# A change to a kernel

A Trainium2 kernel in raw Bass. Each change is traced through the code before it is run; then its result is given, and at the end why.

## The inputs

From the reference program:

~~~python
D_MODEL = 1024
BATCH = 1
SEQ = 512
DEPTH = 2
CHUNK = 64
N_EVEN = (DEPTH + 1) // 2
N_ODD = DEPTH // 2
GLA_HEADS = 4
GLA_DK = 64
GLA_DV = 128
GLA_GATE_RANK = 16
GLA_TAU = 16.0
SWA_Q_HEADS = 8
SWA_KV_HEADS = 2
SWA_HEAD_DIM = 64
SWA_WINDOW = 128
SWA_WINDOW_CHUNKS = SWA_WINDOW // CHUNK
ROPE_THETA = 10000.0
GDN_HEADS = 8
GDN_DK = 128
GDN_DV = 128
CONV_K = 4
CONV_CH = 2 * GDN_HEADS * GDN_DK + GDN_HEADS * GDN_DV
D_FF = ((8 * D_MODEL + 3 * 256 - 1) // (3 * 256)) * 256
ALPHA = (2 * DEPTH) ** 0.25
BETA_INIT = (8 * DEPTH) ** -0.25
LN_EPS = 1e-5
RMS_EPS = 1e-6
EVEN_WIDTHS = (GLA_HEADS * GLA_DK, GLA_HEADS * GLA_DK, GLA_HEADS * GLA_DV, GLA_GATE_RANK,
               GLA_HEADS * GLA_DV, SWA_Q_HEADS * SWA_HEAD_DIM, SWA_KV_HEADS * SWA_HEAD_DIM,
               SWA_KV_HEADS * SWA_HEAD_DIM)
EVEN_IN = sum(EVEN_WIDTHS)
EVEN_MIX = GLA_HEADS * GLA_DV + SWA_Q_HEADS * SWA_HEAD_DIM
ODD_WIDTHS = (CONV_CH, GDN_HEADS, GDN_HEADS, GDN_HEADS * GDN_DV)
def setup_inputs(seed: int = 0) -> dict:
    key = jax.random.key(seed)
    ks = jax.random.split(key, 24)
    f32 = jnp.float32
    nrm = lambda kk, shape, scale: jax.random.normal(kk, shape, f32) * scale
    dt0 = jnp.exp(jax.random.uniform(ks[10], (N_ODD, GDN_HEADS), f32, math.log(1e-3), math.log(1e-1)))
    return {
        'x': nrm(ks[0], (BATCH, SEQ, D_MODEL), 1.0),
        'ev_w_in': nrm(ks[1], (N_EVEN, D_MODEL, EVEN_IN), D_MODEL ** -0.5),
        'ev_gla_w_a2': nrm(ks[2], (N_EVEN, GLA_GATE_RANK, GLA_HEADS * GLA_DK), GLA_GATE_RANK ** -0.5),
        'ev_gla_b_a': nrm(ks[3], (N_EVEN, GLA_HEADS * GLA_DK), 0.1),
        'ev_gla_norm_g': 1.0 + nrm(ks[4], (N_EVEN, GLA_HEADS * GLA_DV), 0.02),
        'ev_swa_sinks': nrm(ks[5], (N_EVEN, SWA_Q_HEADS), 1.0),
        'ev_w_out': nrm(ks[6], (N_EVEN, EVEN_MIX, D_MODEL), BETA_INIT * EVEN_MIX ** -0.5),
        'od_w_in': nrm(ks[7], (N_ODD, D_MODEL, ODD_IN), D_MODEL ** -0.5),
        'od_conv_w': nrm(ks[8], (N_ODD, CONV_K, CONV_CH), CONV_K ** -0.5),
        'od_a_log': jnp.log(jax.random.uniform(ks[9], (N_ODD, GDN_HEADS), f32, 1.0, 16.0)),
        'od_dt_bias': dt0 + jnp.log(-jnp.expm1(-dt0)),
        'od_norm_g': 1.0 + nrm(ks[11], (N_ODD, GDN_DV), 0.02),
        'od_w_out': nrm(ks[12], (N_ODD, ODD_MIX, D_MODEL), BETA_INIT * ODD_MIX ** -0.5),
        'ffn_w_gate': nrm(ks[13], (DEPTH, D_MODEL, D_FF), D_MODEL ** -0.5),
        'ffn_w_up': nrm(ks[14], (DEPTH, D_MODEL, D_FF), D_MODEL ** -0.5),
        'ffn_w_down': nrm(ks[15], (DEPTH, D_FF, D_MODEL), BETA_INIT * D_FF ** -0.5),
        'ln1_g': 1.0 + nrm(ks[16], (DEPTH, D_MODEL), 0.02),
        'ln1_b': nrm(ks[17], (DEPTH, D_MODEL), 0.02),
        'ln2_g': 1.0 + nrm(ks[18], (DEPTH, D_MODEL), 0.02),
        'ln2_b': nrm(ks[19], (DEPTH, D_MODEL), 0.02),
    }
def setup_inputs(seed=0):
    import zlib
    import numpy as np
    out = dict(_drawn_inputs(seed))
    spreads = {}
    factors = {'ev_gla_w_a2': 3.332,
     'ev_gla_b_a': 8.0,
     'ev_gla_norm_g': 8.0,
     'ev_swa_sinks': 8.0,
     'od_norm_g': 67.017}
    for name, (base, spread) in spreads.items():
        noise = np.random.default_rng([zlib.crc32(name.encode()), seed]).standard_normal(out[name].shape)
        drawn = base * np.exp(spread * noise) if base else spread * noise
        out[name] = jnp.asarray(drawn.astype(out[name].dtype))
    for name, factor in factors.items():
        out[name] = (out[name] * factor).astype(out[name].dtype)
    return out
~~~

## The kernel

This version passes the check below. Parts that the changes do not touch are left out, as marked.

~~~python
from contextlib import ExitStack
import numpy as np
import concourse.bass as bass
from concourse import mybir
F32 = mybir.dt.float32
F32R = mybir.dt.float32r
I32 = mybir.dt.int32
ALU = mybir.AluOpType
ACT = mybir.ActivationFunctionType
AX = mybir.AxisListType.X
P = 128
D = 1024
SEQ = 512
NT = SEQ // P
KD = D // P
CH = 64
NC = SEQ // CH
DFF = ((8 * D + 3 * 256 - 1) // (3 * 256)) * 256
KF = DFF // P
# ... lines 20 to 22 left out
GH, GDK, GDV, GRANK, TAU = 4, 64, 128, 16, 16.0
QH, KVH, HD = 8, 2, 64
# ... lines 25 to 34 left out
SQ0 = GR0 + GH * GDV
# ... lines 36 to 39 left out
WCOLS = 2048
LEVELS = (1, 2, 4, 8, 16, 32, 64)
QK_AFTER = 2
def shape_constants():
# ... lines 44 to 57 left out
    keep = np.broadcast_to((np.arange(SEQ) % CH != 0).astype(np.float32), (P, SEQ))
    return {
        "c_eye": np.eye(P, dtype=np.float32),
        "c_upto": upto,
        "c_odd": np.ascontiguousarray(np.concatenate([(neg_t == 0.0).astype(np.float32), neg_t, pos_l, levels], 1)),
        "c_rope": np.ascontiguousarray(rope),
        "c_keep": np.ascontiguousarray(keep),
    }
def weight_plan(A):
    blocks = []
    def add(name, w, k0, nk, c0, width):
        view = w[k0 * P:(k0 + nk) * P, c0:c0 + width].rearrange("(k p) n -> p k n", p=P)
        blocks.append((name, k0, nk, width, view))
    def add_tm(name, w, kt, c0, width):
        k0 = 0
        while k0 < kt:
            nk = (kt - k0) % 4 or 4
            add(name, w, k0, nk, c0, width)
            k0 += nk
    ev, od = A["ev_w_in"][0], A["od_w_in"][0]
    def ffn(layer):
        g, u, d = (A[n][layer] for n in ("ffn_w_gate", "ffn_w_up", "ffn_w_down"))
        for f in range(0, KF, 2):
            add(("gate", layer, f), g, 0, KD, f * P, 256)
# ... lines 82 to 89 stand in the diff
    add_tm(("gv",), ev, KD, GV0, 512)
    add_tm(("gr",), ev, KD, GR0, 512)
    for half in range(2):
        add_tm(("mix", 0, half), A["ev_w_out"][0], KD, half * 512, 512)
    ffn(0)
    for part, c0 in ((1, OK0), (0, OQ0), (2, OV0)):
        for n in range(0, KD, 2):
            add(("conv", part * KD + n), od, 0, KD, c0 + n * P, 256)
    for half in range(2):
        add_tm(("og", half), od, KD, OG0 + half * 512, 512)
    for half in range(2):
        add_tm(("mix", 1, half), A["od_w_out"][0], KD, half * 512, 512)
    ffn(1)
    return blocks
# ... lines 104 to 109 left out
FILLED = set(FILLERS.values()) | set(TAIL_FILLERS[0]) | set(TAIL_FILLERS[1])
OG_ORDER = [FILLERS[k] for k in sorted(FILLERS) if FILLERS[k][0] == "og"]
def unit_plan():
    u = []
    tiles = range(NT)
    def ln(i):
        u.extend(("xT", i, k) for k in range(KD))
    def ffn(layer):
        for f in range(0, KF, 2):
# ... lines 119 to 126 stand in the diff
    u += [("a2", 0), ("a2", 1)] + [("gv", t) for t in tiles]
    for t in tiles:
        u += [("score", t, 0), ("score", t, 1), ("kd", t), ("gr", t), ("gattn", t), ("gstate", t, 0), ("gout", t),
# ... lines 130 to 133 left out
    u += [("mix", 0, half, t) for half in range(2) for t in tiles if ("mix", 0, half, t) not in FILLED]
    ln(1)
    ffn(0)
    ln(2)
    for i, n in enumerate(CONV_ORDER):
# ... lines 139 to 147 left out
    for t in tiles:
# ... lines 149 to 164 left out
    u += [("mix", 1, half, t) for half in range(2) for t in tiles if ("mix", 1, half, t) not in FILLED]
    ln(3)
    ffn(1)
    return {key: i for i, key in enumerate(u)}
def trunk_kernel(nc, A, out):
    blocks = weight_plan(A)
    NB = len(blocks)
    unit = unit_plan()
    first_block = {}
    for b, blk in enumerate(blocks):
        first_block.setdefault(blk[0], b)
    ctx = ExitStack()
    with ctx:
        base = (nc.sbuf_base + 63) // 64 * 64
        here = [base]
        def sb(name, shape, dt=F32, at=None):
            size = (int(np.prod(shape[1:])) * 4 + 31) // 32 * 32
            off = here[0] if at is None else at
            if at is None:
                here[0] += size
            assert off + size <= nc.sbuf_usable_end, (name, off + size)
            return nc.alloc_sbuf_tensor_at(name, shape, dt, offset=off)
        w_raw = sb("w_raw", [P, 2, WCOLS])
        w_hi = sb("w_hi", [P, 2, WCOLS], F32R)
# ... lines 189 to 195 stand in the diff
        convw = sb("convw", [P, CONV_K * 3 * KD])
        sinks = sb("sinks", [P, QH])
        a_log = sb("a_log", [P, GDN_H])
# ... lines 199 to 202 left out
        rstd = sb("rstd", [P, NT])
# ... lines 204 to 216 left out
        s_max = sb("s_max", [P, QH])
        s_snk = sb("s_snk", [P, QH])
        s_den = sb("s_den", [P, QH])
        g_mu = sb("g_mu", [P, GH])
        g_var = sb("g_var", [P, GH])
        ARENA = here[0]
        q_pad = sb("q_pad", [P, GH, SEQ])
        g_q = sb("g_q", [P, 2, SEQ])
        g_k = sb("g_k", [P, 2, SEQ])
        g_kd = sb("g_kd", [P, 2, SEQ])
# ... lines 227 to 233 stand in the diff
        g_norm = sb("g_norm", [P, GH * GDV])
        g_at = sb("g_at", [P, GH, P])
        g_kdt = sb("g_kdt", [P, 2, P])
# ... lines 237 to 239 left out
        r_tmp = sb("r_tmp", [P, 4, QH, RH])
        s_v = sb("s_v", [P, NT, KVH * HD])
        s_vsh = sb("s_vsh", [P, NT, KVH * HD])
        s_qT = sb("s_qT", [P, QH // 2, SEQ])
        s_kT = sb("s_kT", [P, 2 * KVH, CH + SEQ])
        q_rot_at = here[0]
        q_rot = sb("q_rot", [P, NT, QH * HD])
        k_pad = sb("k_pad", [P, NT, 2 * KVH, P])
        s_p = sb("s_p", [P, 2, 512], at=q_rot_at)
        s_pT = sb("s_pT", [P, 2, 512], at=q_rot_at + 4096)
        o_tm = sb("o_tm", [P, 2, D], at=q_rot_at + 8192)
        here[0] = ARENA
        h_hi = sb("h_hi", [P, KF, SEQ], F32R)
        h_lo = sb("h_lo", [P, KF, SEQ], F32R)
        ln_rows = sb("ln_rows", [P, 2, D])
        f_ab = sb("f_ab", [P, 4, SEQ])
        rows_at = ARENA + 2 * KF * SEQ * 4
        vec_rows = sb("vec_rows", [P, P], at=rows_at)
        conv_rows = sb("conv_rows", [P, P], at=rows_at + 512)
        here[0] = ARENA
        qkv = sb("qkv", [P, 3 * KD, SEQ])
        gate_s = sb("gate_s", [P, NT, D])
        o_upto = sb("o_upto", [P, P])
# ... lines 263 to 268 left out
        ba_raw = sb("ba_raw", [P, KD, P], at=here[0])
        ba_hi = sb("ba_hi", [P, KD, P], F32R, at=here[0] + KD * P * 4)
        ba_lo = sb("ba_lo", [P, KD, P], F32R, at=here[0] + 2 * KD * P * 4)
        ba_fm = sb("ba_fm", [BA, SEQ], at=here[0])
# ... lines 273 to 279 left out
        OO = sb("OO", [P, GDN_H, P])
        banks = [ctx.enter_context(nc.psum_tensor(f"bank{i}", [P, 512], F32)) for i in range(8)]
        def sem(name):
            return ctx.enter_context(nc.semaphore(name))
# ... lines 284 to 290 stand in the diff
        w_used = sem("w_used")
        consts = sem("consts")
        zeroed = sem("zeroed")
        def bank(key):
            return banks[unit[key] % 8]
        def full(e, key):
            if e is nc.vector or e is nc.scalar:
                e.drain()
            e.wait_ge(bank_full[unit[key] % 8], unit[key] // 8 + 1)
        def taken(e, key):
# ... lines 301 to 309 stand in the diff
        count = 0
        for b, (name, k0, nk, width, _) in enumerate(blocks):
            last = b + 1 == NB or blocks[b + 1][0] != name
# ... lines 313 to 318 left out
            else:
                key = {"skv": ("skv", NT - 1), "sq": ("sq", NT - 1), "gv": ("gv", NT - 1), "gr": ("gr", NT - 1),
                       "gq": ("gq", 1), "gk": ("gk", 1), "ga": ("ga",)}.get(name[0])
# ... lines 322 to 324 left out
                    key = ("conv", name[1] + 1)
                elif key is None:
# ... lines 327 to 333 stand in the diff
            "ba_landed", "ba_hi_ready", "ba_lo_ready", "ba_exp", "ba_mid", "g_ready", "dec_ready", "dec_exp", "conv_raw", "conv_silu",
            "conv_sq", "rn_ready", "gu_ready", "e_ready", "ga_arg", "gt_arg", "ga_exp", "gt_exp", "gate_ready", "eye_ready", "s0_ready", "o_sq",
# ... lines 336 to 350 left out
        tile_cols = [slice(t * P, (t + 1) * P) for t in range(NT)]
        hsl = [slice(0, Q4), slice(Q4, GDN_H)]
        N_CONST, N_CONST_ODD = 15, 4
        @block_.sync
        def _(sp):
# ... lines 356 to 369 stand in the diff
            small.append((vec_rows[64:66, :], A["ev_gla_b_a"].rearrange("l (k p) -> (l k) p", p=P)))
            small.append((conv_rows[0:96, :], A["od_conv_w"][0].rearrange("c (n p) -> (c n) p", p=P)))
            small.append((sinks[:, :], A["ev_swa_sinks"][0:1, :].broadcast_to([P, QH])))
            small.append((a_log[:, :], A["od_a_log"][0:1, :].broadcast_to([P, GDN_H])))
            small.append((dt_bias[:, :], A["od_dt_bias"][0:1, :].broadcast_to([P, GDN_H])))
            small.append((onorm_row[:, :], A["od_norm_g"][0:1, :].broadcast_to([P, P])))
            small.append((g_a2[:, :], A["ev_gla_w_a2"][0]))
            small.append((g_keep[:, :], A["c_keep"]))
            small.append((g_norm[:, :], A["ev_gla_norm_g"][0:1, :].broadcast_to([P, GH * GDV])))
            small.append((rope[:, :, :, :], A["c_rope"].rearrange("p (t c r) -> p t c r", t=NT, c=2)))
            for dst, src in small:
                sp.dma_start(dst, src).then_inc(consts, 16)
            assert len(small) == N_CONST
            def load_until(b):
                while at[0] < b:
                    load_block(at[0])
                    at[0] += 1
            def load_ln(i):
                g, v = (("ln1_g", "ln1_b"), ("ln2_g", "ln2_b"))[(i + 1) % 2]
                layer = (i - 1) // 2
                for j, nm in enumerate((g, v)):
# ... lines 391 to 396 stand in the diff
            load_until(first_block[("down", 0, 1)])
            sp.wait_ge(s["x_affine"], 2 * NT)
            load_ln(2)
            load_until(first_block[("gate", 1, 0)] + 1)
            taken(sp, ("oT", 1, NT - 1, 1))
            load_ln(3)
            load_until(first_block[("down", 1, 1)])
            sp.wait_ge(s["x_affine"], 6 * NT)
            load_ln(4)
            load_until(NB)
            for t in range(NT):
                sp.wait_ge(y_ready[t], 2)
                sp.dma_start(out[0, t * P:(t + 1) * P, :], x_tm[:, t, :]).then_inc(s["out_sent"], 16)
            sp.wait_ge(s["out_sent"], 16 * NT)
# ... lines 411 to 420 stand in the diff
                for k in range(1, KD, 2):
# ... lines 422 to 432 stand in the diff
            affine, turned = {}, {}
            for i, name in ((1, ("gate", 0, 0)), (2, ("conv", KD)), (3, ("gate", 1, 0))):
# ... lines 435 to 465 left out
            def delta_rule():
# ... lines 467 to 469 left out
                for t in range(NT):
                    for hg in range(2):
                        taken(pool, ("drow", t, hg))
                        pool.tensor_tensor(GT[:, hsl[hg], :], GU[:, hsl[hg], :],
                                           o_negt[:, :].unsqueeze(1).broadcast_to([P, 4, P]), ALU.add)\
# ... lines 475 to 485 left out
                    for name in (("og", 1), ("mix", 1, 0)):
                        if t == SPLIT_IN[name]:
                            split_lo(first_block[name])
                            split_lo(first_block[name] + 1)
# ... lines 490 to 496 stand in the diff
                if b == first_block[("gr",)] + 1:
                    for t in range(NT):
# ... lines 499 to 501 left out
                if b in turned:
                    low_parts(turned[b])
                    if turned[b] == 2:
                        pool.wait_ge(s["ba_hi_ready"], 1)
                        pool.tensor_tensor(ba_lo[:, :, :], ba_raw[:, :, :], ba_hi[:, :, :].bitcast(F32), ALU.subtract)\
                            .then_inc(s["ba_lo_ready"], 1)
                if b in affine:
                    i, t = affine[b]
                    n = 2 * (NT * (i - 1) + t)
                    full(pool, ("xT", i, KD - 1))
                    pool.wait_ge(s["ln_landed"], 32 * i)
                    pool.tensor_tensor(x_tm[:, t, :], x_tm[:, t, :], ln_rows[:, 0, :], ALU.mult)\
                        .then_inc(s["x_affine"], 1)
                    pool.wait_ge(s["x_affine"], n + 1)
                    pool.tensor_tensor(x_tm[:, t, :], x_tm[:, t, :], ln_rows[:, 1, :], ALU.add)\
# ... lines 517 to 519 left out
            pool.wait_ge(s["ln_landed"], 32 * 4)
            for t in range(NT // 2):
                pool.wait_ge(s["z_norm"], NT * 3 + t + 1)
                pool.tensor_tensor(x_tm[:, t, :], x_tm[:, t, :], ln_rows[:, 0, :], ALU.mult).then_inc(y_ready[t], 1)
                pool.wait_ge(y_ready[t], 1)
                pool.tensor_tensor(x_tm[:, t, :], x_tm[:, t, :], ln_rows[:, 1, :], ALU.add).then_inc(y_ready[t], 1)
        @block_.scalar
        def _(act):
            steps = [0]
            split = [0]
            def link(ins):
                steps[0] += 1
                ins.then_inc(s["act_step"], 1)
                act.wait_ge(s["act_step"], steps[0])
# ... lines 534 to 551 stand in the diff
                for t in range(NT):
                    act.wait_ge(s["ln_var"], NT * (i - 1) + t + 1)
                    act.activation(rstd[:, t:t + 1], mv[:, t, 1:2], ACT.Sqrt, bias=eps[:, 0:1])\
                       .then_inc(s["ln_stat"], 1)
            def round_o(layer, t):
                for i in range(2):
                    full(act, ("oT", layer, t, i))
                    act.activation(x_hi[:, 4 * i:4 * i + 4, tile_cols[t]], fm4(("oT", layer, t, i)),
                                   ACT.Copy).then_inc(s["o_hi_ready"], 1)
            def ffn(layer):
                for f in range(0, KF, 2):
                    b = first_block[("gate", layer, f)]
                    split_to(b + 1)
                    for j in range(2):
# ... lines 566 to 568 left out
                        take(act.activation(f_ab[:, j, :], bank(("gate", layer, f + j))[:, :], ACT.Silu),
                             ("gate", layer, f + j))
                    split_to(b + 2)
                    for j in range(2):
                        taken(act, ("up", layer, f + j))
                        act.activation(h_hi[:, f + j, :], f_ab[:, 2 + j, :], ACT.Copy).then_inc(s["h_hi_ready"], 1)
# ... lines 575 to 588 stand in the diff
            split_to(first_block[("gk",)])
            for n in range(2):
                full(act, ("gq", n))
                take(act.activation(g_q[:, n, :], bank(("gq", n))[:, :], ACT.Copy, scale=GDK ** -0.5), ("gq", n))
            split_to(first_block[("ga",)])
            for n in range(2):
                full(act, ("gk", n))
                take(act.activation(g_k[:, n, :], bank(("gk", n))[:, :], ACT.Copy), ("gk", n))
            split_to(first_block[("gv",)])
            full(act, ("ga",))
            take(act.activation(g_ga[:, :], bank(("ga",))[0:GRANK, :], ACT.Copy), ("ga",))
            split_to(first_block[("gv",)] + 1)
            for t in range(NT):
                full(act, ("qT", t))
                take(act.activation(s_qT[:, :, tile_cols[t]], fm4(("qT", t)), ACT.Copy), ("qT", t))
                full(act, ("kT", t))
                take(act.activation(s_kT[:, :, CH + t * P:CH + (t + 1) * P], fm4(("kT", t)), ACT.Copy), ("kT", t))
            act.wait_ge(s["a2_mid"], 2)
            link(act.activation(g_e[:, :, :], g_kd[:, :, :], ACT.Exp))
# ... lines 608 to 654 left out
            for dst, c0, n in ((o_upto, 0, P), (o_negt, P, P), (o_posl, 2 * P, P)):
                act.dma_start(dst[:, :], A["c_odd"][:, c0:c0 + n]).then_inc(consts, 16)
# ... lines 657 to 660 left out
            act.activation(ba_hi[:, :, :], ba_raw[:, :, :], ACT.Copy).then_inc(s["ba_hi_ready"], 1)
# ... lines 662 to 749 left out
            split_to(NB - 1)
            layer_norm(4)
        @block_.vector
        def _(dve):
            steps = [0]
            def link(ins):
                steps[0] += 1
                ins.then_inc(s["dve_step"], 1)
                dve.wait_ge(s["dve_step"], steps[0])
            def k4(key):
                return bank(key)[:, :].rearrange("p (k n) -> p k n", k=4)
# ... lines 761 to 764 left out
            def round_x(i):
                gcol = 32 * ((i + 1) % 2) + 8 * ((i - 1) // 2)
                def low(k):
                    dve.wait_ge(s["x_hi_ready"], KD * i + k + 1)
                    dve.tensor_tensor(x_lo[:, k, :], f_ab[:, k % 4, :], x_hi[:, k, :].bitcast(F32), ALU.subtract)\
                       .then_inc(s[("x_lo_even", "x_lo_odd")[k % 2]], 1)
                for k in range(KD):
                    full(dve, ("xT", i, k))
# ... lines 773 to 787 stand in the diff
                    cols = x_hi[:, 4 * i:4 * i + 4, tile_cols[t]].bitcast(F32)
                    take(dve.tensor_tensor(x_lo[:, 4 * i:4 * i + 4, tile_cols[t]], k4(("oT", layer, t, i)), cols,
                                           ALU.subtract), ("oT", layer, t, i))
            def layer_norm(i, group, layer):
                def normalise(t):
                    dve.wait_ge(s["ln_stat"], NT * (i - 1) + t + 1)
                    link(dve.reciprocal(rstd[:, t:t + 1], rstd[:, t:t + 1]))
                    if i == 4 and t >= NT // 2:
                        dve.wait_ge(s["ln_landed"], 32 * 4)
                        dve.scalar_tensor_tensor(x_tm[:, t, :], x_tm[:, t, :], mv[:, t, 0:1], ln_rows[:, 0, :],
                                                 ALU.subtract, ALU.mult).then_inc(y_ready[t], 1)
                        dve.wait_ge(y_ready[t], 1)
                        dve.scalar_tensor_tensor(x_tm[:, t, :], x_tm[:, t, :], rstd[:, t:t + 1], ln_rows[:, 1, :],
                                                 ALU.mult, ALU.add).then_inc(y_ready[t], 1)
                        return
                    dve.tensor_scalar(x_tm[:, t, :], x_tm[:, t, :], mv[:, t, 0:1], rstd[:, t:t + 1],
                                      ALU.subtract, ALU.mult).then_inc(s["z_norm"], 1)
                for half in range(2):
                    for t in range(NT):
                        if (group, layer, half, t) not in FILLED:
                            add_sublayer(i, group, layer, half, t)
                        if half:
                            dve.wait_ge(s["half_stats"], 2 * NT * (i - 1) + NT + t + 1)
                            dve.bn_aggr(mv[:, t, :], stats[:, t, :, :].rearrange("p a b -> p (a b)"))\
                               .then_inc(s["ln_var"], 1)
                            if t:
                                normalise(t - 1)
                normalise(NT - 1)
            def add_sublayer(i, group, layer, half, t):
# ... lines 817 to 822 stand in the diff
                taken(dve, key)
                dve.bn_stats(stats[:, t, half, :], cols).then_inc(s["half_stats"], 1)
            def ffn(layer):
                for f in range(KF):
                    n = layer * KF + f
                    taken(dve, ("gate", layer, f))
                    full(dve, ("up", layer, f))
                    take(dve.tensor_tensor(f_ab[:, 2 + f % 2, :], bank(("up", layer, f))[:, :], f_ab[:, f % 2, :],
                                           ALU.mult), ("up", layer, f))
# ... lines 832 to 842 stand in the diff
                sin = over_heads(rope[:, t, 1, :], heads)
                a, b, c, d = (r_tmp[:, i, 0:heads, :] for i in range(4))
                dve.tensor_tensor(a, src[:, :, 0:RH], cos, ALU.mult)
                dve.tensor_tensor(b, src[:, :, RH:HD], sin, ALU.mult)
                dve.tensor_tensor(c, src[:, :, RH:HD], cos, ALU.mult)
                link(dve.tensor_tensor(d, src[:, :, 0:RH], sin, ALU.mult))
# ... lines 849 to 854 stand in the diff
                last = rotate(src, even[:, :, 0, 0:HD], t, KVH)
                take(last, ("skv", t))
                taken(dve, ("skv", t))
                dve.tensor_copy(even[:, :, 1, HD:P], even[:, :, 0, 0:HD]).then_inc(s["k_rotated"], 1)
# ... lines 859 to 868 stand in the diff
                     ("a2", n))
                taken(dve, ("a2", n))
                dve.scalar_tensor_tensor(g_kd[:, n, :], g_B[:, n, :], -1.0, g_B[:, n, :], ALU.mult, ALU.min)\
                   .then_inc(s["a2_mid"], 1)
            dve.wait_ge(s["a2_exp"], 1)
            link(dve.scalar_tensor_tensor(g_kd[:, :, :], g_B[:, :, :], 0.0, g_e[:, :, :], ALU.min, ALU.subtract))
            for n in range(2):
                dve.tensor_tensor_scan(g_B[:, n, :], g_keep[:, :], g_kd[:, n, :], 0.0, ALU.mult, ALU.add)\
# ... lines 877 to 879 left out
            for n in range(2):
                bv = g_B[:, n, :].rearrange("p (c l) -> p c l", l=CH)
                ins = dve.tensor_tensor(s_p[:, n, :].rearrange("p (c l) -> p c l", l=CH),
                                        bv[:, :, CH - 1:CH].broadcast_to([P, NC, CH]), bv, ALU.subtract)
            ins.then_inc(s["g_gate"], 1)
            dve.wait_ge(s["g_exp"], 1)
            taken(dve, ("gq", 1))
            for e in range(2):
                rows = slice(e * GDK, (e + 1) * GDK)
# ... lines 889 to 891 left out
            taken(dve, ("gk", 1))
# ... lines 893 to 897 left out
            for t in range(NT):
# ... lines 899 to 940 left out
                sq = r_tmp[:, 0:2, :, :].rearrange("p a b c -> p (a b c)")
                link(dve.tensor_tensor(sq, o_tm[:, t % 2, 0:512], o_tm[:, t % 2, 0:512], ALU.mult))
                dve.tensor_reduce(g_var[:, :], heads4(sq), AX, ALU.add).then_inc(s["o_var"], 1)
# ... lines 944 to 967 left out
            for i, n in enumerate(CONV_ORDER):
# ... lines 969 to 971 left out
                for back in range(1, CONV_K):
                    tap = (CONV_K - 1 - back) * 3 * KD + n
                    dst = conv_acc(i)[:, back:]
# ... lines 975 to 1019 left out
            def out_square_sum(t):
                for hg in range(2):
                    dve.wait_ge(s["o_sq"], 2 * t + hg + 1)
                    dve.tensor_reduce(oms[:, hsl[hg]], M1[:, hsl[hg], :], AX, ALU.add).then_inc(s["ov_ready"], 1)
# ... lines 1024 to 1028 left out
            for t in range(NT):
# ... lines 1030 to 1118 left out
                for hg in H if t < NT - 1 else ():
                    key = ("kv", t, hg)
                    full(dve, key)
                    for h in range(4 * hg, 4 * hg + 4):
                        ins = dve.scalar_tensor_tensor(ST[:, h, :], ST[:, h, :], edl[:, h:h + 1],
                                                       k4(key)[:, h % 4, :], ALU.mult, ALU.add)
# ... lines 1125 to 1132 left out
            round_x(3)
# ... lines 1134 to 1136 left out
        def _(pe):
            def fill(key):
# ... lines 1139 to 1141 left out
                return bank(key)
            def done(ins, key):
                ins.then_inc(bank_full[unit[key] % 8], 1)
            def mm3(out_ap, st, mv_, start, stop):
                pe.matmul(out_ap, st[0], mv_[0], start=start, stop=False)
# ... lines 1147 to 1155 stand in the diff
                return tuple(w[:, b % 2, at_:at_ + width] for w in (w_hi, w_lo))
            def xcols(k, cols):
                return x_hi[:, k, cols], x_lo[:, k, cols]
            def hcols(k, cols):
                return h_hi[:, k, cols], h_lo[:, k, cols]
            ALL = slice(0, SEQ)
            def fm_block(b, keys, fresh=None, width=P):
# ... lines 1163 to 1165 left out
                for n, k in steps:
                    if n == 0:
                        weights_there(b, k)
                    if fresh is not None and n == 0:
                        low_part_there(pe, fresh, k)
                    ps = fill(keys[n]) if k == 0 else bank(keys[n])
# ... lines 1172 to 1174 left out
            def tm_group(name, wait_k, src=xcols, kt=KD, in_turn=False, tiles=range(NT)):
                b = first_block[name]
                while b < NB and blocks[b][0] == name:
                    _, k0, nk, width, _v = blocks[b]
                    steps = [(kk, t) for kk in range(nk) for t in tiles]
                    if in_turn and k0 + nk == kt:
                        steps = [(kk, t) for t in tiles for kk in range(nk)]
                    waited = -1
                    for kk, t in steps:
                        if kk > waited:
                            weights_there(b, kk)
                            wait_k(k0 + kk)
                            waited = kk
                        key = (*name, t)
                        ps = fill(key) if k0 + kk == 0 else bank(key)
                        ins = mm3(ps[:, 0:width], src(k0 + kk, tile_cols[t]), weights(b, kk, 0, width),
                                  k0 + kk == 0, k0 + kk == kt - 1)
                        if k0 + kk == kt - 1:
                            done(ins, key)
                    if k0 + nk < kt:
                        ins.then_inc(w_used, 1)
                    b += 1
            def no_wait(k):
# ... lines 1198 to 1208 left out
                done(ins, key)
            def filler(t, place):
                if (t, place) in FILLERS:
# ... lines 1212 to 1221 stand in the diff
                        if t == NT - 1:
                            done(ins, ("xT", i, k))
            def turn_o(layer, t):
                for i in range(2):
# ... lines 1226 to 1231 left out
                    for j in range(4):
                        k = 4 * i + j
                        src = o_tm[:, t % 2, k * P:(k + 1) * P] if layer == 0 else OO[:, k, :]
                        ins = pe.transpose(ps[:, j * P:(j + 1) * P], src, eye[:, :])
                    done(ins, ("oT", layer, t, i))
            def mix_and_norm(layer):
                def have(k):
                    taken(pe, ("oT", layer, NT - 1, k // 4))
                for half in range(2):
                    tiles = [t for t in range(NT) if ("mix", layer, half, t) not in FILLED]
                    tm_group(("mix", layer, half), have, in_turn=half == 1, tiles=tiles)
                turn_x(2 * layer + 1)
            def ffn(layer):
                for f in range(0, KF, 2):
                    fresh = 2 * layer + 1 if f == 0 else None
                    b = first_block[("gate", layer, f)]
                    fm_block(b, [("gate", layer, f), ("gate", layer, f + 1)], fresh)
                    fm_block(b + 1, [("up", layer, f), ("up", layer, f + 1)])
                def have(k):
# ... lines 1251 to 1264 stand in the diff
            for t in range(NT):
                ps = fill(("qT", t))
                taken(pe, ("sq", t))
                for j in range(4):
                    ins = pe.transpose(ps[:, j * P:(j + 1) * P], q_rot[:, t, j * P:(j + 1) * P], eye[:, :])
# ... lines 1270 to 1272 left out
                for j in range(4):
                    ins = pe.transpose(ps[:, j * P:(j + 1) * P], k_pad[:, t, j, :], eye[:, :])
# ... lines 1275 to 1279 left out
            tm_group(("gv",), no_wait)
# ... lines 1281 to 1405 left out
            for t in range(NT):
# ... lines 1407 to 1479 left out
                for hg in H:
                    taken(pe, ("ws", t, hg))
                    taken(pe, ("qk", t, hg))
                    ps = bank(("o", t, hg))
# ... lines 1484 to 1499 left out
def kernel(**inputs):
    import concourse.bacc as bacc
    from concourse.bass_utils import run_bass_kernel_spmd
    nc = bacc.Bacc("TRN2", target_bir_lowering=False, num_devices=1)
# ... lines 1504 to 1509 stand in the diff
    out = nc.dram_tensor("out_dram", (1, SEQ, D), F32, kind="ExternalOutput").ap()
    trunk_kernel(nc, views, out)
    r = run_bass_kernel_spmd(nc, [arrays], core_ids=[0])
    return r.results[0]["out_dram"]
~~~

## The check

Each version is built for the chip and then run in the instruction-level simulator with its race detector on. The run must end, and the outputs must be finite and agree with the reference within bounds. A version can fail by a data race, a semaphore race, a deadlock, NaN or inf, wrong values, a read of memory that it has not written, or a refusal by the build. The simulator fills memory that was never written with NaN and refuses most reads of bytes that still belong to an earlier tile.

## Change 1, to the kernel above

~~~diff
--- before.py
+++ after.py
@@ -82,8 +82,8 @@
             add(("up", layer, f), u, 0, KD, f * P, 256)
         for half in range(2):
             add_tm(("down", layer, half), d, KF, half * 512, 512)
+    add_tm(("sq",), ev, KD, SQ0, 512)
     add(("skv",), ev, 0, KD, SKV0, 2 * KVH * HD)
-    add_tm(("sq",), ev, KD, SQ0, 512)
     add(("gq",), ev, 0, KD, GQ0, 256)
     add(("gk",), ev, 0, KD, GK0, 256)
     add(("ga",), ev, 0, KD, GA0, P)
@@ -119,8 +119,7 @@
             u.extend([("gate", layer, f), ("gate", layer, f + 1), ("up", layer, f), ("up", layer, f + 1)])
         for half in range(2):
             u.extend(("down", layer, half, t) for t in tiles)
-    ln(0)
-    u += [("skv", t) for t in tiles] + [("const", 0), ("const", 1)] + [("sq", t) for t in tiles]
+    u += [("sq", t) for t in tiles] + [("skv", t) for t in tiles] + [("const", 0), ("const", 1)]
     u += [("gq", 0), ("gq", 1), ("gk", 0), ("gk", 1), ("ga",)]
     for t in tiles:
         u += [("qT", t), ("kT", t)]
@@ -189,7 +188,9 @@
         w_lo = sb("w_lo", [P, 2, WCOLS], F32R)
         x_hi = sb("x_hi", [P, KD, SEQ], F32R)
         x_lo = sb("x_lo", [P, KD, SEQ], F32R)
+        x_at = here[0]
         x_tm = sb("x_tm", [P, NT, D])
+        x_fm = sb("x_fm", [P, KD, SEQ], at=x_at)
         eye = sb("eye", [P, P])
         small0 = here[0]
         lnc = sb("lnc", [P, 66])
@@ -227,7 +228,9 @@
         g_B = sb("g_B", [P, 2, SEQ])
         g_e = sb("g_e", [P, 2, SEQ])
         g_v = sb("g_v", [P, NT, GH * GDV])
+        g_r_at = here[0]
         g_r = sb("g_r", [P, NT, GH * GDV])
+        warm = sb("warm", [P, SEQ], F32R, at=g_r_at)
         g_ga = sb("g_ga", [GRANK, SEQ])
         g_a2 = sb("g_a2", [GRANK, GH * GDK])
         g_keep = sb("g_keep", [P, SEQ])
@@ -284,7 +287,8 @@
         bank_full = [sem(f"bank_full{i}") for i in range(8)]
         bank_taken = [sem(f"bank_taken{i}") for i in range(8)]
         w_landed = [sem(f"w_landed{i}") for i in range(2)]
-        x_landed = [sem(f"x_landed{t}") for t in range(NT)]
+        x_fm_landed = [sem(f"x_fm_landed{k}") for k in range(KD)]
+        w_first = [sem(f"w_first{k}") for k in range(4)]
         y_ready = [sem(f"y_ready{t}") for t in range(NT)]
         w_hi_ready = sem("w_hi_ready")
         w_lo_ready = sem("w_lo_ready")
@@ -301,9 +305,14 @@
             e.wait_ge(bank_taken[unit[key] % 8], unit[key] // 8 + 1)
         def take(ins, key):
             ins.then_inc(bank_taken[unit[key] % 8], 1)
-        def half_cols(b, half):
+        def pieces(b):
             _, _, nk, width, _v = blocks[b]
-            return slice(0, nk // 2 * width) if half == 0 else slice(nk // 2 * width, nk * width)
+            n = nk if b == 0 else 2
+            return [slice(i * nk // n * width, (i + 1) * nk // n * width) for i in range(n)]
+        def split_count(b, i):
+            return i + 1 if b == 0 else 2 * b + 2 + i + 1
+        def split_all(b):
+            return split_count(b, len(pieces(b)) - 1)
         def low_part_there(e, i, k):
             e.wait_ge(s[("x_lo_even", "x_lo_odd")[k % 2]], KD // 2 * i + k // 2 + 1)
         block_end = []
@@ -327,7 +336,7 @@
                     key = (*name, NT - 1)
                 block_end.append((bank_full[unit[key] % 8], unit[key] // 8 + 1))
         s = {n: sem(n) for n in (
-            "eye_landed", "ln_landed", "x_hi_ready", "x_lo_even", "x_lo_odd", "z_norm", "half_stats", "ln_stat", "ln_var",
+            "eye_landed", "x_landed", "ln_landed", "warm_ready", "x_hi_ready", "x_lo_even", "x_lo_odd", "z_norm", "half_stats", "ln_stat", "ln_var",
             "x_affine", "out_sent", "act_step", "dve_step", "o_hi_ready", "h_hi_ready", "h_lo_ready",
             "sv_copied", "sv_shifted", "k_rotated", "a2_exp", "a2_mid", "g_scan", "g_exp", "g_gate",
             "k_decayed", "q_gated", "k_gated", "s_shift", "s_prob", "o_var", "o_rstd", "o_even", "gr_ready",
@@ -356,14 +365,14 @@
             def load_block(b):
                 name, k0, nk, width, view = blocks[b]
                 if b >= 2:
-                    sp.wait_ge(w_lo_ready, 2 * (b - 1))
+                    sp.wait_ge(w_lo_ready, split_all(b - 2))
                 dst = w_raw[:, b % 2, 0:nk * width].rearrange("p (k n) -> p k n", k=nk)
                 sp.dma_start(dst, view).then_inc(w_landed[b % 2], 16)
-            load_block(0)
+            for k in range(KD):
+                sp.dma_start(x_fm[:, k, :], A["x_fm"][k * P:(k + 1) * P, :]).then_inc(x_fm_landed[k], 16)
+                if k == 4:
+                    load_block(1)
             sp.dma_start(eye[:, :], A["c_eye"]).then_inc(s["eye_landed"], 16)
-            for t in range(NT):
-                sp.dma_start(x_tm[:, t, :], A["x"][0, t * P:(t + 1) * P, :]).then_inc(x_landed[t], 16)
-            load_block(1)
             small = [(upto[:, :], A["c_upto"])]
             for i, nm in enumerate(("ln1_g", "ln1_b", "ln2_g", "ln2_b")):
                 small.append((vec_rows[16 * i:16 * i + 16, :], A[nm].rearrange("l (k p) -> (l k) p", p=P)))
@@ -391,6 +400,10 @@
                     sp.dma_start(ln_rows[:, j, :], A[nm][layer:layer + 1, :].broadcast_to([P, D]))\
                       .then_inc(s["ln_landed"], 16)
             at = [2]
+            load_until(first_block[("gk",)])
+            low_part_there(sp, 0, KD - 2)
+            low_part_there(sp, 0, KD - 1)
+            sp.dma_start(x_tm[:, :, :], A["x"][0].rearrange("(t p) d -> p t d", p=P)).then_inc(s["x_landed"], 16)
             load_until(first_block[("gate", 0, 0)] + 1)
             taken(sp, ("oT", 0, NT - 1, 1))
             load_ln(1)
@@ -411,10 +424,8 @@
         @block_.gpsimd
         def _(pool):
             def split_lo(b):
-                name, k0, nk, width, _v = blocks[b]
-                for half in range(2):
-                    c = half_cols(b, half)
-                    pool.wait_ge(w_hi_ready, 2 * b + half + 1)
+                for i, c in enumerate(pieces(b)):
+                    pool.wait_ge(w_hi_ready, split_count(b, i))
                     pool.tensor_tensor(w_lo[:, b % 2, c], w_raw[:, b % 2, c], w_hi[:, b % 2, c].bitcast(F32),
                                        ALU.subtract).then_inc(w_lo_ready, 1)
             def low_parts(i):
@@ -422,11 +433,13 @@
                     pool.wait_ge(s["x_hi_ready"], KD * i + k + 1)
                     pool.tensor_tensor(x_lo[:, k, :], f_ab[:, k % 4, :], x_hi[:, k, :].bitcast(F32), ALU.subtract)\
                         .then_inc(s["x_lo_odd"], 1)
+            split_lo(0)
+            split_lo(1)
+            pool.memset(s_vsh[:, :, :], 0.0).then_inc(zeroed, 1)
+            pool.memset(s_kT[:, :, 0:CH], 0.0).then_inc(zeroed, 1)
             pool.memset(q_pad[:, :, :], 0.0).then_inc(zeroed, 1)
             pool.memset(g_at[:, :, :], 0.0).then_inc(zeroed, 1)
             pool.memset(g_S[:, :, :, :], 0.0).then_inc(zeroed, 1)
-            pool.memset(s_kT[:, :, 0:CH], 0.0).then_inc(zeroed, 1)
-            pool.memset(s_vsh[:, :, :], 0.0).then_inc(zeroed, 1)
             pool.memset(ones[:, :], 1.0).then_inc(zeroed, 1)
             pool.memset(eps[:, 0:1], LN_EPS).then_inc(zeroed, 1)
             pool.memset(eps[:, 1:2], RMS_EPS).then_inc(zeroed, 1)
@@ -490,7 +503,7 @@
                     if t + 1 < NT:
                         prepare(t + 1)
                 gate_output(NT - 1)
-            for b in range(NB):
+            for b in range(2, NB):
                 if first_block[("og", 1)] <= b < first_block[("mix", 1, 1)]:
                     continue
                 split_lo(b)
@@ -534,18 +547,15 @@
             def split_to(b):
                 while split[0] <= min(b, NB - 1):
                     i = split[0]
-                    act.wait_ge(w_landed[i % 2], 16 * (i // 2 + 1))
+                    act.wait_ge(w_landed[i % 2], 16 * (i // 2 + i % 2))
                     if i >= 2:
                         act.wait_ge(*block_end[i - 2])
-                        act.wait_ge(w_lo_ready, 2 * (i - 1))
-                    for half in range(2):
-                        c = half_cols(i, half)
+                        act.wait_ge(w_lo_ready, split_all(i - 2))
+                    for c in pieces(i):
                         act.activation(w_hi[:, i % 2, c], w_raw[:, i % 2, c], ACT.Copy).then_inc(w_hi_ready, 1)
                     split[0] += 1
             def round_x(i):
                 for k in range(KD):
-                    if i == 0 and k == 3:
-                        split_to(first_block[("sq",)])
                     taken(act, ("xT", i, k))
                     act.activation(x_hi[:, k, :], f_ab[:, k % 4, :], ACT.Copy).then_inc(s["x_hi_ready"], 1)
             def layer_norm(i):
@@ -575,14 +585,29 @@
                     split_to(b + 3)
             def fm4(key):
                 return bank(key)[:, :].rearrange("p (k n) -> p k n", k=4)
+            _, _, nk, width, view = blocks[0]
+            for kk, c in enumerate(pieces(0)):
+                act.dma_start(w_raw[:, 0, c], view[:, kk, :]).then_inc(w_first[kk], 16)
+            act.wait_ge(s["warm_ready"], 1)
+            act.activation(rstd[:, 0:1], warm[:, 0:1].bitcast(F32), ACT.Copy)
+            def round_first(k):
+                act.wait_ge(x_fm_landed[k], 16)
+                act.activation(x_hi[:, k, :], x_fm[:, k, :], ACT.Copy).then_inc(s["x_hi_ready"], 1)
+            for kk, c in enumerate(pieces(0)):
+                act.wait_ge(w_first[kk], 16)
+                act.activation(w_hi[:, 0, c], w_raw[:, 0, c], ACT.Copy).then_inc(w_hi_ready, 1)
+                round_first(kk)
+            split[0] = 1
+            round_first(4)
+            split_to(1)
+            for k in range(5, KD):
+                round_first(k)
+            split_to(first_block[("gq",)])
             act.wait_ge(zeroed, 8)
-            split_to(0)
-            round_x(0)
             for t in range(NT):
                 full(act, ("skv", t))
                 act.activation(s_v[:, t, :], bank(("skv", t))[:, KVH * HD:2 * KVH * HD], ACT.Copy)\
                    .then_inc(s["sv_copied"], 1)
-            split_to(first_block[("sq",)] + 1)
             act.wait_ge(s["sv_copied"], NT)
             act.dma_start(s_vsh[CH:P, :, :], s_v[0:CH, :, :]).then_inc(s["sv_shifted"], 16)
             act.dma_start(s_vsh[0:CH, 1:NT, :], s_v[CH:P, 0:NT - 1, :]).then_inc(s["sv_shifted"], 16)
@@ -773,15 +798,10 @@
                     if k >= 4:
                         low_part_there(dve, i, k - 4)
                     src = bank(("xT", i, k))[:, :]
-                    if i == 0:
-                        take(dve.tensor_copy(f_ab[:, k % 4, :], src), ("xT", i, k))
-                    else:
-                        take(dve.tensor_scalar(f_ab[:, k % 4, :], src, lnc[:, gcol + k:gcol + k + 1],
-                                               lnc[:, gcol + 16 + k:gcol + 17 + k], ALU.mult, ALU.add), ("xT", i, k))
-                    if k and (k % 2 or i == 0):
+                    take(dve.tensor_scalar(f_ab[:, k % 4, :], src, lnc[:, gcol + k:gcol + k + 1],
+                                           lnc[:, gcol + 16 + k:gcol + 17 + k], ALU.mult, ALU.add), ("xT", i, k))
+                    if k % 2:
                         low(k - 1)
-                if i == 0:
-                    low(KD - 1)
             def round_o(layer, t):
                 for i in range(2):
                     dve.wait_ge(s["o_hi_ready"], 2 * (NT * layer + t) + i + 1)
@@ -817,6 +837,8 @@
                 key = (group, layer, half, t)
                 if i > 1:
                     dve.wait_ge(s["x_affine"], 2 * NT * (i - 2) + 2 * (t + 1))
+                else:
+                    dve.wait_ge(s["x_landed"], 16)
                 full(dve, key)
                 cols = x_tm[:, t, half * 512:(half + 1) * 512]
                 take(dve.scalar_tensor_tensor(cols, cols, ALPHA, bank(key)[:, :], ALU.mult, ALU.add), key)
@@ -832,11 +854,13 @@
                     dve.wait_ge(s["h_hi_ready"], n + 1)
                     dve.tensor_tensor(h_lo[:, f, :], f_ab[:, 2 + f % 2, :], h_hi[:, f, :].bitcast(F32), ALU.subtract)\
                        .then_inc(s["h_lo_ready"], 1)
-            round_x(0)
-            low_part_there(dve, 0, KD - 2)
-            low_part_there(dve, 0, KD - 1)
-            dve.memset(k_pad[:, :, :, :].rearrange("p a b c -> p (a b c)"), 0.0).then_inc(zeroed, 1)
-            dve.wait_ge(zeroed, 9)
+            dve.memset(warm[:, :].bitcast(F32), 0.0).then_inc(s["warm_ready"], 1)
+            for k in range(KD):
+                dve.wait_ge(s["x_hi_ready"], k + 1)
+                dve.tensor_tensor(x_lo[:, k, :], x_fm[:, k, :], x_hi[:, k, :].bitcast(F32), ALU.subtract)\
+                   .then_inc(s[("x_lo_even", "x_lo_odd")[k % 2]], 1)
+            link(dve.memset(k_pad[:, :, :, :].rearrange("p a b c -> p (a b c)"), 0.0))
+            dve.wait_ge(zeroed, 8)
             dve.wait_ge(consts, 16 * N_CONST)
             def rotate(src, dst, t, heads):
                 cos = over_heads(rope[:, t, 0, :], heads)
@@ -849,6 +873,10 @@
                 dve.tensor_tensor(dst[:, :, 0:RH], a, b, ALU.subtract)
                 return dve.tensor_tensor(dst[:, :, RH:HD], c, d, ALU.add)
             for t in range(NT):
+                full(dve, ("sq", t))
+                dst = q_rot[:, t, :].rearrange("p (h d) -> p h d", h=QH)
+                take(rotate(bank(("sq", t))[:, :].rearrange("p (h d) -> p h d", h=QH), dst, t, QH), ("sq", t))
+            for t in range(NT):
                 dve.wait_ge(s["sv_copied"], t + 1)
                 even = k_pad[:, t, :, :].rearrange("p (g e) c -> p g e c", e=2)
                 src = bank(("skv", t))[:, 0:KVH * HD].rearrange("p (h d) -> p h d", h=KVH)
@@ -859,10 +887,6 @@
             for i, (dst, n) in enumerate(((lnc, 66), (convw, 96))):
                 full(dve, ("const", i))
                 take(dve.tensor_copy(dst[:, 0:n], bank(("const", i))[:, 0:n]), ("const", i))
-            for t in range(NT):
-                full(dve, ("sq", t))
-                dst = q_rot[:, t, :].rearrange("p (h d) -> p h d", h=QH)
-                take(rotate(bank(("sq", t))[:, :].rearrange("p (h d) -> p h d", h=QH), dst, t, QH), ("sq", t))
             for n in range(2):
                 full(dve, ("a2", n))
                 take(dve.tensor_scalar(g_B[:, n, :], bank(("a2", n))[:, :], lnc[:, 64 + n:65 + n], None, ALU.add),
@@ -1147,9 +1171,9 @@
                 pe.matmul(out_ap, st[0], mv_[1], start=False, stop=False)
                 return pe.matmul(out_ap, st[1], mv_[0], start=False, stop=stop)
             def weights_there(b, kk):
-                nk = blocks[b][2]
-                if kk in (0, nk // 2):
-                    pe.wait_ge(w_lo_ready, 2 * b + (1 if kk == 0 else 2))
+                nk, n = blocks[b][2], len(pieces(b))
+                if kk % (nk // n) == 0:
+                    pe.wait_ge(w_lo_ready, split_count(b, kk // (nk // n)))
             def weights(b, kk, c0, width):
                 n = blocks[b][3]
                 at_ = kk * n + c0
@@ -1212,10 +1236,7 @@
                     tile_of(FILLERS[t, place])
             def turn_x(i):
                 for t in range(NT):
-                    if i == 0:
-                        pe.wait_ge(x_landed[t], 16)
-                    else:
-                        pe.wait_ge(s["z_norm"], NT * (i - 1) + t + 1)
+                    pe.wait_ge(s["z_norm"], NT * (i - 1) + t + 1)
                     for k in range(KD):
                         ps = fill(("xT", i, k)) if t == 0 else bank(("xT", i, k))
                         ins = pe.transpose(ps[:, tile_cols[t]], x_tm[:, t, k * P:(k + 1) * P], eye[:, :])
@@ -1251,14 +1272,16 @@
                     pe.wait_ge(s["h_lo_ready"], layer * KF + k + 1)
                 for half in range(2):
                     tm_group(("down", layer, half), have, hcols, KF, in_turn=half == 1)
+            pe.wait_ge(s["warm_ready"], 1)
+            for _ in range(8):
+                pe.matmul(bank(("skv", NT - 1))[:, :], warm[:, 0:P], warm[:, :], start=True, stop=True)
+            tm_group(("sq",), lambda k: low_part_there(pe, 0, k))
+            tm_group(("skv",), no_wait)
             pe.wait_ge(s["eye_landed"], 16)
-            turn_x(0)
-            tm_group(("skv",), lambda k: low_part_there(pe, 0, k))
             pe.wait_ge(consts, 16 * N_CONST)
             for i, (src, n) in enumerate(((vec_rows, 66), (conv_rows, 96))):
                 ps = fill(("const", i))
                 done(pe.transpose(ps[:, 0:n], src[0:n, :], eye[0:n, 0:n]), ("const", i))
-            tm_group(("sq",), no_wait)
             fm_block(first_block[("gq",)], [("gq", 0), ("gq", 1)])
             fm_block(first_block[("gk",)], [("gk", 0), ("gk", 1)])
             fm_block(first_block[("ga",)], [("ga",)])
@@ -1504,6 +1527,7 @@
     arrays, views = {}, {}
     given = {n: np.ascontiguousarray(inputs[n]) for n in _INS}
     given.update(shape_constants())
+    given["x_fm"] = np.ascontiguousarray(given["x"][0].T)
     for name, a in given.items():
         arrays[name + "_dram"] = a
         views[name] = nc.dram_tensor(name + "_dram", a.shape, mybir.dt.from_np(a.dtype), kind="ExternalInput").ap()
~~~

### Trace

**1. The diff, in order.**
- `weight_plan`: `("sq",)` becomes blocks 0 and 1 (nk 4, width 512), `skv` block 2. `gq` stays 3, `gk` 4, `ga` 5.
- `unit_plan`: `ln(0)` goes. `sq` takes units 0-3, `skv` 4-7, `const` 8-9.
- `x_fm` shares the bytes of `x_tm`; `warm` lies on `g_r`.
- Semaphores: `x_fm_landed[8]`, `w_first[4]`, `x_landed`, `warm_ready`.
- `pieces`, `split_count` and `split_all` replace `half_cols`.
- SP: loads of `x_fm`, block 1 after k 4, a late `x_tm` load.
- Pool: blocks 0 and 1 split first, memsets reordered, loop from 2.
- ACT: weight DMAs, `round_first`, new `w_landed` count.
- DVE: `warm` memset, low parts from `x_fm`, `k_pad` memset off `zeroed`, `sq` rotation before `skv` and `const`.
- PE: warm matmuls, `sq`, `skv`, then `const`.
- Host: `given["x_fm"]`, the transpose of x.

**2. Units and banks.** The old prefix was 8 + 4 + 2 + 4 = 18 units, the new one 4 + 4 + 2 = 10. The shift is 8, so `gq` 0 goes from unit 18 to 10, bank 2 both times. `const` 0 and 1 get units 8 and 9, banks 0 and 1, second use, behind `sq` 0 and `sq` 1. Both engines derive counts from `unit`, so bank counts agree.

**3. Split counts.** Block 0 has 4 pieces, counts 1-4. Block 1: 2·1+2+1 = 5 and 6. Block 2: 7 and 8. `split_all(0)` = 4 and `split_all(1)` = 6. `weights_there(0, kk)` waits at each kk for kk+1. For nk 8, the wait falls at kk 0 and 4; for nk 2, at 0 and 1. The counts are continuous.

**4. Landing counts.** `16 * (i // 2 + i % 2)`: block 1 gives 16, block 2 gives 16, block 3 gives 32, block 4 gives 32. Block 0 landed on `w_first`, so slot 0's first increment on `w_landed[0]` is block 2's. Matches.

**5. Can the start deadlock?** ACT splits block 0, rounds x 0-4, then waits for block 1, which SP issues without a wait. Pool splits 0 and 1 before its memsets. SP loads 2 (count 4) and 3 (count 6) before its wait on the low parts. ACT's `split_to(3)` needs `block_end[0]` and `block_end[1]`, both from the `sq` group, whose inputs (x_lo from DVE, w_lo from pool) do not need ACT any further. No cycle.

**6. `x_fm` under `x_tm`.** SP waits `x_lo_even` ≥ 4 and `x_lo_odd` ≥ 4. DVE increments those after reading `x_fm`, and each DVE step waited `x_hi_ready` from ACT. All readers have finished when `x_tm` is loaded. Its first arithmetic use waits `x_landed` 16. Closed.

**7. `warm`.** It occupies the start of `g_r`. PE and ACT wait `warm_ready` before reading. `g_r` holds data from the `gr` banks, filled by later matmuls in PE's queue, and the Trainium skill's TensorE page says matmuls start and complete in program order. The warm matmuls write bank 7, first used by `skv` 3, also a later matmul with `start`. ACT writes `rstd[:, 0:1]` long before layer norm. The zeros are written through a float32 bitcast and read as float32r; the Trainium skill does not say whether a builder check objects.

**8. `zeroed`.** Pool now issues s_vsh, s_kT, q_pad, g_at, g_S, ones and two eps: 8. DVE and ACT wait 8. `k_pad` is linked on DVE itself, so its later rotation writes are ordered.

**9. The arena: who holds the bytes of `q_rot` when `const` is transposed?** `vec_rows` is at ARENA + 2·22·512·4 = 90112, to 90624; `conv_rows` covers 90624 to 91136. First layout in bytes: q_pad 8192, g_q 12288, g_k 16384, g_kd 20480, g_B 24576, g_e 28672, g_v 36864, g_r 45056, g_ga 47104, g_a2 48128, g_keep 50176, g_norm 52224, g_at 54272, g_kdt 55296. Lines 237-239 are left out; call their size S. Then r_tmp (4·8·32·4 = 4096), s_v 2048, s_vsh 2048, s_qT 8192, s_kT 9216. So `q_rot` starts at 80896 + S and ends at 89088 + S, where `k_pad` starts.

**10. What bounds S?** In the passing version DVE zeroes `k_pad` before it waits for `consts`, while SP's DMA into `vec_rows` is unordered with it. That is clean only if `k_pad` misses the rows; it begins below their end otherwise, so 89088 + S ≥ 91136 and S ≥ 2048. With S at least 2048, `q_rot` reaches past 91136. It misses the rows only if 80896 + S ≥ 91136, S ≥ 10240. The missing lines plausibly hold `g_S`, `rope` (1024) and perhaps `upto` (512), so several KiB, and `g_S` would have to be about 8.5 KiB or more to escape. The exact S is not visible, but overlap holds for the whole range 2048 to 10239.

**11. Old order on those bytes.** The old DVE took `("const", 0)` and `("const", 1)` with `full(dve, ("const", i))` before the `sq` loop wrote `q_rot`. PE had therefore finished reading `vec_rows` and `conv_rows`. That order protected the overlay.

**12. New order.** DVE waits `consts`, then for t = 0..3 `full(dve, ("sq", t))` and `rotate(...)` into `q_rot[:, t, :]`. All four come before any `full` on `const`. PE runs `sq`, `skv`, then `pe.wait_ge(consts, ...)`, `fill(("const", i))` and `pe.transpose(ps[:, 0:n], src[0:n, :], ...)`. The fill for `const` 0 waits only for bank 0, taken by `sq` 0; `const` 1 waits for `sq` 1.

**13. Which tile meets the rows?** Their offset in `q_rot` is 9216 − S, at 2048 bytes per tile. For S = 2048 it is 7168, tile 3; for S = 3584 it is 5632, tile 2; for S = 5120 it is 4096, tile 2. PE's transpose waits for tile 0 or 1 only, so DVE's writes to tile 2 or 3 have no order with PE's read. `eye_landed` and `consts` are SP's increments and order neither. This is a two-engine access to the same bytes with nothing between. For a larger S the rows would fall in tile 0 or 1, and the write could come surely first, giving wrong LN and conv constants instead.

**14. Remaining places.** ACT's weight DMA: `view[:, kk, :]` is [P, 512] into a 512-column piece, legal. The `k_pad` memset formerly waited for `f_ab` readers (98304 onward); no layer-0 user of `f_ab` remains, so that overlay is free. `s_vsh` and `s_kT` memsets precede ACT's `wait_ge(zeroed, 8)`. The host transpose yields [1024, 512], matching `x_fm[:, k, :]`.

**15. Weighing.** Queue counts, banks and the x overlay hold. The fault is the moved `sq` rotation, whose `q_rot` writes cover `vec_rows`/`conv_rows` while PE may still read them for `const`. Ranked first is the unordered write against read; corrupted constants follow on the same bytes. Uncertainty rests in the unseen S. The forecast is a data race.

Verdict before the run: it fails with a data race (chance of passing: 14 in 100).

### Result

The version failed with a data race.

~~~text
RaceCondition: Single-core race (core 0)
READ(vec_rows_115) without proper synchronization with prior op WRITE(q_rot_106) which is DVE instruction #27, but this READ is only synchronized with DVE instructions through #16.
Prior Instruction I-2668 : DVE TensorTensor wait:S[dve_step]>=4 out=[dt.float32@q_rot_106_set+1024:[[2048, 128], [64, 8], [1, 32]]] in=[dt.float32@r_tmp_101_set:[[1024, 128], [1, 256]], dt.float32@r_tmp_101_set+256:[[1024, 128], [1, 256]]] op=AluOpType.subtract 
Current Instruction I-4879 :  PE Matmult wait:S[bank_taken0]>=1 out=[dt.float32@bank0_set:[[512, 128], [1, 66]]] in=[dt.float32@eye_56_set:[[128, 66], [1, 66]], dt.float32@vec_rows_115_set:[[128, 66], [1, 128]]] start_tensor_calc=True stop_tensor_calc=True is_transpose=True tile_size=(128, 128) tile_position=(0, 0)  update:S[bank_full0]++1
~~~

## Trying a fix

Steps 12 and 13 found it: DVE #27, the first subtract of `sq` tile 2, writes `q_rot` at +1024 elements, while PE's transpose reads `vec_rows` after only `bank_taken0` >= 1, hence DVE #16. Both row tiles need bytes free until that read; `g_r` past `warm` offers them.

~~~diff
--- before.py
+++ after.py
@@ -257,5 +257,5 @@
         ln_rows = sb("ln_rows", [P, 2, D])
         f_ab = sb("f_ab", [P, 4, SEQ])
-        rows_at = ARENA + 2 * KF * SEQ * 4
+        rows_at = g_r_at + SEQ * 4
         vec_rows = sb("vec_rows", [P, P], at=rows_at)
         conv_rows = sb("conv_rows", [P, P], at=rows_at + 512)
~~~

Rows at `g_r_at + 2048` take 1024 of the 6144 bytes of `g_r` past `warm`, so `q_rot` misses them whatever S is and the early rotation stays. `g_r` is likely filled only after PE's `gr` matmuls, later in its queue than both `const` transposes. No count or space total changes. The risks are an earlier use of `g_r` in a left-out line, or a later fault, such as in the new `x_tm` load, that this race hid. Chance of passing: 77 in 100.

The patched version failed with a data race.

~~~text
RaceCondition: Single-core race (core 0)
WRITE(r_tmp_101) without proper synchronization with prior op READ(r_tmp_101) which is DVE instruction #33, but this WRITE is only synchronized with DVE instructions through #32.
Prior Instruction I-2677 : DVE TensorTensor wait:S[dve_step]>=5 out=[dt.float32@q_rot_106_set+1536:[[2048, 128], [64, 8], [1, 32]]] in=[dt.float32@r_tmp_101_set:[[1024, 128], [1, 256]], dt.float32@r_tmp_101_set+256:[[1024, 128], [1, 256]]] op=AluOpType.subtract 
Current Instruction I-2680 : DVE TensorTensor wait:S[sv_copied]>=1 out=[dt.float32@r_tmp_101_set:[[1024, 128], [1, 64]]] in=[dt.float32@bank4_set:[[512, 128], [64, 2], [1, 32]], dt.float32@rope_100_set:[[256, 128], [0, 2], [1, 32]]] op=AluOpType.mult 
~~~

### A second try, on top of the first

The run shows the first fault gone and another, which it hid, in view. DVE #33, the first subtract of `sq` tile 3, reads `r_tmp`; the first multiply of `skv` tile 0 writes it, synchronized only through #32. Within the `sq` loop, `full` drains DVE before each tile. Within the `skv` loop, `taken(dve, ("skv", t))` waits for the last add. The `skv` loop enters only on `sv_copied`, which is ACT's and says nothing of DVE's own pipeline. The change put `sq` in front of it; before, nothing had used `r_tmp` there, and `full` on `const` stood between the loops. A wait for the last add of `sq`, #34, or an explicit drain repairs it. One `taken` after the loop does, since `bank_taken3` is raised by that add; the other boundaries keep theirs.

~~~diff
--- before.py
+++ after.py
@@ -877,4 +877,5 @@
                 dst = q_rot[:, t, :].rearrange("p (h d) -> p h d", h=QH)
                 take(rotate(bank(("sq", t))[:, :].rearrange("p (h d) -> p h d", h=QH), dst, t, QH), ("sq", t))
+            taken(dve, ("sq", NT - 1))
             for t in range(NT):
                 dve.wait_ge(s["sv_copied"], t + 1)
~~~

`("sq", 3)` is unit 3, so DVE waits `bank_taken3` >= 1, reached by its own earlier add: no deadlock and no changed count. The bank's next increment belongs to `("gq", 1)`, unit 11, whose fill waits for the same count, so it comes after the counted one. The `skv` loop already rests on this kind of wait. What remains is a third fault later in the run, above all around `g_r` or `x_tm`. Chance of passing: 80 in 100.

The patched version passed the check.

The run confirms the two edits together; the wait was never run without the move, and the patched version was not run on a chip. The patch cures both faults: the rows get bytes that `q_rot` does not touch, and one wait orders `r_tmp`. It keeps the early `sq` rotation and adds one wait of DVE on its own work, between `sq` tile 3 and `skv` tile 0. That `g_r` is free until the `gr` matmuls was a guess at left-out lines; the check raised nothing against it.

## Why change 1 failed

Two rules decide the case. Between compute instructions of two engines, a read must be synchronized with the write of its bytes, and a write with the earlier reads of its bytes, and between two DVE instructions too; both come from the messages.

`vec_rows` was protected before the change by `full(dve, ("const", i))`, which DVE passed before its `sq` loop. `consts` and `eye_landed` come from DMAs and do not order DVE's rotations against PE's read.

`r_tmp` had no earlier user before the `skv` loop. After that loop came its last `taken(dve, ("skv", t))`, and then the drain in each `full` of the `const` and `sq` loops. With `sq` in front, the `skv` loop has an earlier user of `r_tmp`, and its first multiply waits only for `sv_copied`, which does not cover the last `sq` rotation.

A chip could be harmed by the first fault too (not run). The Trainium skill's architecture page says engines run in parallel and synchronize only through semaphores, so rotated queries can replace the rows that feed `lnc`. Nothing printed shows whether a chip would meet the second fault, a write after a read on one engine.

The trace in hindsight. The forecast was right. Steps 11 to 13 decided it: the lost `const`-before-`sq` order, and a `fill` that waits for tile 0 only.

The trace missed the second fault. Step 12 lists the new order of the loops, but no step asks what separates the last `sq` rotation from the first `skv` rotation on `r_tmp`.

Step 14 is false in "no layer-0 user of `f_ab` remains". `ffn(0)` still writes `f_ab`; only the `i == 0` rounding went, so none is left before the `k_pad` memset.

Steps 9, 10 and 13 rested on the left-out size S. Step 10's sizes for the missing buffers were a guess, and its bound S >= 2048 was an inference from the passing version. The result settles the overlap, at tile 2, as step 13 computed for S = 3584 and 5120; it does not give S. Step 7's doubt about the float32r bitcast closes for the check, since the patched version passed.

To carry over. When a change moves a producer loop ahead of a reader on another engine, add up the offsets of buffers placed with `at=`, and find which wait used to keep the moved writes after the last read of the shared bytes. Then check each new neighbour of the moved loop for scratch that both use, on the same engine too.
